# A change to a kernel

A Trainium2 kernel in raw Bass. Each change is traced through the code before it is run; then its result is given, and at the end why.

## The inputs

From the reference program:

~~~python
D_MODEL = 2048
BATCH = 1
SEQ = 256
DEPTH = 1
DEC_BATCH = 8
DEC_SEQ = 4
PAST_LEN = 2048
PAGE_SIZE = 128
N_META = 16
D_CONV = D_MODEL
CONV_W = 3
GLA_HEADS = 4
GLA_DK = D_MODEL // 2 // GLA_HEADS
GLA_DV = D_MODEL // GLA_HEADS
GLA_HK = GLA_HEADS * GLA_DK
GLA_HV = GLA_HEADS * GLA_DV
GATE_RANK = 16
GATE_NORM = 16.0
CHUNK = 64
D_FF = 4 * D_MODEL
ALPHA = (2 * DEPTH) ** 0.25
BETA = (8 * DEPTH) ** -0.25
EPS = 1e-5
SPLITS = (D_CONV, D_CONV, D_CONV, GLA_HK, GLA_HK, GLA_HV, GLA_HV, GATE_RANK, D_MODEL, D_MODEL)
D_IN_PROJ = D_CONV * 3 + GLA_HK * 2 + GLA_HV * 2 + GATE_RANK + D_MODEL * 2
kernel_name = 'gated_conv_gla_hybrid_step'
_drawn_inputs = setup_inputs
def setup_inputs(seed: int = 0) -> dict:
    key = jax.random.key(seed)
    ks = jax.random.split(key, 20)
    f32 = jnp.float32
    n = lambda k, shape, s: jax.random.normal(k, shape, f32) * s
    return {
        'x_prompt': n(ks[0], (BATCH, SEQ, D_MODEL), 1.0),
        'x_sample': n(ks[1], (DEC_BATCH, DEC_SEQ, D_MODEL), 1.0),
        'state_conv': n(ks[2], (DEPTH, DEC_BATCH, CONV_W - 1, D_CONV), 1.0),
        'state_gla': n(ks[3], (DEPTH, DEC_BATCH, GLA_HEADS, GLA_DK, GLA_DV), 1.0),
        'meta': n(ks[4], (N_META, D_MODEL), 1.0),
        'ln_in_w': 1.0 + n(ks[5], (D_MODEL,), 0.02),
        'ln_in_b': n(ks[6], (D_MODEL,), 0.02),
        'w_in': n(ks[7], (DEPTH, D_MODEL, D_IN_PROJ), D_MODEL ** -0.5),
        'conv_w': n(ks[8], (DEPTH, CONV_W, D_CONV), CONV_W ** -0.5),
        'w_a2': n(ks[9], (DEPTH, GATE_RANK, GLA_HK), GATE_RANK ** -0.5),
        'b_a2': n(ks[10], (DEPTH, GLA_HK), 0.1),
        'gn_w': 1.0 + n(ks[11], (DEPTH, GLA_DV), 0.02),
        'w_o': n(ks[12], (DEPTH, D_MODEL, D_MODEL), BETA * D_MODEL ** -0.5),
        'ln1_w': 1.0 + n(ks[13], (DEPTH, D_MODEL), 0.02),
        'ln1_b': n(ks[14], (DEPTH, D_MODEL), 0.02),
        'w1': n(ks[15], (DEPTH, D_MODEL, D_FF), D_MODEL ** -0.5),
        'w2': n(ks[16], (DEPTH, D_FF, D_MODEL), BETA * D_FF ** -0.5),
        'ln2_w': 1.0 + n(ks[17], (DEPTH, D_MODEL), 0.02),
        'ln2_b': n(ks[18], (DEPTH, D_MODEL), 0.02),
    }
def setup_inputs(seed=0):
    import zlib
    import numpy as np
    out = dict(_drawn_inputs(seed))
    spreads = {}
    factors = {'gn_w': 8.0, 'ln1_b': 2.674, 'ln2_w': 2.819, 'ln2_b': 2.841}
    for name, (base, spread) in spreads.items():
        noise = np.random.default_rng([zlib.crc32(name.encode()), seed]).standard_normal(out[name].shape)
        drawn = base * np.exp(spread * noise) if base else spread * noise
        out[name] = __import__('jax').numpy.asarray(drawn.astype(out[name].dtype))
    for name, factor in factors.items():
        out[name] = (out[name] * factor).astype(out[name].dtype)
    return out
~~~

## The kernel

This version passes the check below. Parts that the changes do not touch are left out, as marked.

~~~python
from contextlib import ExitStack
import concourse.bass as bass
from concourse import mybir
F32 = mybir.dt.float32
F32R = mybir.dt.float32r
BF16 = mybir.dt.bfloat16
ALU = mybir.AluOpType
ACT = mybir.ActivationFunctionType
AX_X = mybir.AxisListType.X
P = 128
D = 2048
KT = D // P
META, SEQ = 16, 256
# ... lines 14 to 16 left out
T = PROMPT + DEC
N = T - META
HEADS, DK, DV = 4, 256, 512
DT = DK // P
RANK = 16
FF = 4 * D
CW = 3
EPS = 1e-5
ALPHA = 2.0 ** 0.25
GW = 512
NB = GW // P
UK = 2
UNITS = KT // UK
SLOTS = 4
HG = 8
# ... lines 32 to 35 left out
NTT = N // TT
# ... lines 37 to 39 left out
WG, WA, WGA, WGB = 5 * D, 6 * D, 6 * D + RANK, 7 * D + RANK
P_INW, P_INB, P_LW, P_LB, P_BA, P_GN, P_CW = 0, 16, 32, 48, 64, 72, 76
P_ALL = P_CW + CW * KT
# ... lines 43 to 48 left out
]
BEFORE = [7, 6, 5, 1]
# ... lines 51 to 59 stand in the diff
UPDATE_AFTER = [SLOTS + 3, UNITS, UNITS + 2]
Q_LO = 64
QW = Q_LO + 48
def build(nc, x_prompt, x_sample, state_conv, state_gla, meta, ln_in_w, ln_in_b, w_in, conv_w,
          w_a2, b_a2, gn_w, w_o, ln1_w, ln1_b, w1, w2, ln2_w, ln2_b,
          y_prompt, y_sample, conv_prompt, gla_prompt, conv_sample, gla_sample):
    w_in, w_o, w1, w2 = w_in[0], w_o[0], w1[0], w2[0]
    with ExitStack() as ctx:
        scope = [ctx]
        def sb(name, shape, dt=F32):
            return scope[-1].enter_context(nc.sbuf_tensor(name, shape, dt))
        def sem(name):
            return ctx.enter_context(nc.semaphore(name))
# ... lines 73 to 75 left out
        x_hi = sb("x_hi", [P, KT, T], F32R)
        x_lo = sb("x_lo", [P, KT, T], F32R)
        mix = sb("mix", [P, KT, N])
        ident = sb("ident", [P, P])
        ones = sb("ones", [P, P])
        params = sb("params", [P, P_ALL])
        stats = sb("stats", [P, NTT, KT // NB, 6])
        mv = sb("mv", [P, NTT, 2])
        var = sb("var", [P, NTT])
        neg_mean = sb("neg_mean", [P, NTT])
        rstd = sb("rstd", [P, NTT])
        nbias = sb("nbias", [P, NTT])
        minus_half = sb("minus_half", [P, NTT])
# ... lines 89 to 91 left out
        mask = sb("mask", [P, 8, P], BF16)
        mask2 = sb("mask2", [P, 5, 48], BF16)
# ... lines 94 to 99 stand in the diff
        def phase(alloc):
            with ExitStack() as inner:
# ... lines 102 to 105 left out
        def start_buffers():
            return (sb("xrow", [P, 3, D]), sb("wa1", [P, KT, P]), sb("wa1_parts", [P, KT, WA_W], F32R),
                    sb("a1_low", [RANK, T]), sb("hf", [P, HF_SLOTS, T]), sb("prow", [P, P]), sb("strow", [16, D]),
                    sb("stats_in", [P, 2, 4, 6]), sb("unused", [P, D]), sb("sums", [P, 2]))
        xrow, wa1, wa1_parts, a1_low, hf, prow, strow, stats_in, unused, sums = phase(start_buffers)
        def head_buffers():
            return dict(
                lev=sb("lev", [P, 4, DT, T]), eb=sb("eb", [P, DT, T]), kh=sb("kh", [P, DT, T]),
                bT=sb("bT", [P, DT, T]), qh=sb("qh", [P, DT, CHUNK]), prod=sb("prod", [P, 4, CHUNK]),
# ... lines 115 to 121 stand in the diff
                tails=sb("tails", [P, NB, 18]), ebl=sb("ebl", [P, DT, 11]),
# ... lines 123 to 129 stand in the diff
        tailrow = ktok[0:18, :, :, :].rearrange("p a b c -> p (a b c)")
        def state_parts():
# ... lines 132 to 134 left out
        def tail_buffers():
            return (sb("f_hi", [P, KT, N], F32R), sb("f_lo", [P, KT, N], F32R),
                    sb("pair", [P, 2, NB, N]), sb("diag", [P, 2, NTT, TT]), sb("yrow", [P, NTT, D]),
# ... lines 138 to 147 left out
        gbank = [ctx.enter_context(nc.psum_tensor(f"gbank{n}", [P, 512], F32)) for n in range(4)]
# ... lines 149 to 155 left out
        g_full = [sem(f"g_full{n}") for n in range(4)]
        g_free = [sem(f"g_free{n}") for n in range(4)]
# ... lines 158 to 160 left out
        st_landed = sem("st_landed")
        wa1_landed = sem("wa1_landed")
# ... lines 163 to 178 stand in the diff
        dve_step = sem("dve_step")
        act_step = sem("act_step")
# ... lines 181 to 187 left out
        wa2h_landed = sem("wa2h_landed")
# ... lines 189 to 212 left out
        s0_stored = [sem(f"s0_stored{s}") for s in range(S0_SLOTS)]
        S_final = sem("S_final")
        S_stored = sem("S_stored")
        m_ready = sem("m_ready")
        tail_stored = sem("tail_stored")
# ... lines 218 to 266 left out
        def split_hi(act, g, i, with_k=None):
            s = i % SLOTS
            act.wait_ge(raw_landed[s], landed(g, i))
            if with_k is not None:
                act.wait_ge(k_landed[s], 16 * (2 * with_k + 1 + i // SLOTS))
            if i >= SLOTS:
                act.wait_ge(units_used, (UNITS - 1) * g + i - SLOTS + 1)
            elif not (isinstance(g, int) and g == 0):
                if i < SLOTS - 1:
                    act.wait_ge(units_used, (UNITS - 1) * (g - 1) + i + SLOTS + 1)
                else:
                    act.wait_ge(bank_full, banks_full(g - 1, NB - 1))
            nc.scalar.activation(w_hi[:, s, :, :], raw[:, s, :, :], ACT.Copy).then_inc(hi_ready, 1)
        def split_lo(dve, g, i):
            s = i % SLOTS
            dve.wait_ge(hi_ready, UNITS * g + i + 1)
            nc.vector.tensor_tensor(w_lo[:, s, :, :], raw[:, s, :, :], w_hi[:, s, :, :].bitcast(F32),
                                    ALU.subtract).then_inc(lo_ready, 1)
        def dense_group(pe, g, a_hi, a_lo, cols, operand=None, between=None, after=None, second=None):
            for i in range(UNITS):
                s = i % SLOTS
                pe.wait_ge(lo_ready, SLOTS + UNITS * g + i + 1)
                if operand is not None:
                    pe.wait_ge(*operand(i))
                for n in range(NB):
                    if i == 0:
                        pe.wait_ge(bank_free[n], bank_frees(g - 1))
                    c0, c1 = cols[n]
                    out = bank[n][:, 0:c1 - c0]
                    for kk in range(UK):
                        kt = UK * i + kk
                        if kt == 1 and n == 0 and second is not None:
                            pe.wait_ge(*second)
                        wh, wl = w_hi[:, s, kk, n * P:(n + 1) * P], w_lo[:, s, kk, n * P:(n + 1) * P]
                        nc.tensor.matmul(out, wh, a_hi[:, kt, c0:c1], start=(kt == 0), stop=False)
                        nc.tensor.matmul(out, wh, a_lo[:, kt, c0:c1], start=False, stop=False)
                        last = nc.tensor.matmul(out, wl, a_hi[:, kt, c0:c1], start=False, stop=(kt == KT - 1))
                    if i == UNITS - 1:
                        last.then_inc(bank_full, 1)
                if i < UNITS - 1:
                    last.then_inc(units_used, 1)
                if i == SLOTS - 1 and between is not None:
                    between()
                if after is not None:
                    after(i)
# ... lines 312 to 321 left out
        ALL, OUT, MIX = [(0, T)] * NB, [(META, T)] * NB, [(0, N)] * NB
        CONV = [(CONV0, T)] * NB
        GROUP_COLS = [CONV, OUT[:DT] + ALL[DT:], ALL, CONV, OUT, OUT, OUT, OUT]
        def transpose(out, in_, rows):
            return nc.tensor.transpose(out, in_, ident[0:rows, 0:rows])
        def row_transposes(pe, first, g, free=None):
            for n in range(NB):
                pe.wait_ge(bank_free[n], bank_frees(g))
                for t in range(NTT):
                    if n == 0:
                        pe.wait_ge(*((g_free[t], first(t)) if free is None else free(t)))
# ... lines 333 to 337 left out
        def _(sp):
            sp.dma_start(xrow[0:META, 2, :], x_prompt[0, 2 * P - META:SEQ, :]).then_inc(x_landed[2], 16)
            sp.dma_start(xrow[META:META + DEC, 2, :], x_sample.rearrange("a b d -> (a b) d")).then_inc(x_landed[2], 16)
            sp.dma_start(xrow[0:META, 0, :], meta).then_inc(x_landed[0], 16)
            sp.dma_start(xrow[META:P, 0, 0:D // 2], x_prompt[0, 0:P - META, 0:D // 2]).then_inc(x_landed[0], 16)
            sp.dma_start(xrow[META:P, 0, D // 2:D], x_prompt[0, 0:P - META, D // 2:D]).then_inc(x_half_landed[0], 16)
            sp.dma_start(xrow[:, 1, 0:D // 2], x_prompt[0, P - META:2 * P - META, 0:D // 2]).then_inc(x_landed[1], 16)
            sp.dma_start(xrow[:, 1, D // 2:D], x_prompt[0, P - META:2 * P - META, D // 2:D]).then_inc(x_half_landed[1], 16)
            for src, at, rows in [(ln_in_w, P_INW, 16), (ln_in_b, P_INB, 16), (ln1_w[0], P_LW, 16), (ln1_b[0], P_LB, 16),
# ... lines 347 to 365 stand in the diff
                        sp.wait_ge(lo_ready, UNITS * (HG * h + j) + i + 1)
                        sp.dma_start(raw[:, s, :, 0:DK], w_in[rows, bass.ds(WQ + h * DK, DK)]
                                     .rearrange("(k p) c -> p k c", p=P)).then_inc(raw_landed[s], 16)
                        sp.dma_start(raw[:, s, :, DK:GW], w_in[rows, bass.ds(WK + h * DK, DK)]
                                     .rearrange("(k p) c -> p k c", p=P)).then_inc(k_landed[s], 16)
            with sp.Fori(0, NB) as j:
                load_group(WO_G + j, w_o, 0, j * GW)
# ... lines 373 to 377 left out
            for m, (t, c) in enumerate(PIECES):
                sp.wait_ge(yb_ready, m + 1)
                a, e = t * TT, (t + 1) * TT
                n_prompt = min(e, SEQ) - a
                sp.dma_start(y_prompt[0, a:a + n_prompt, c], yrow[0:n_prompt, t, c]).then_inc(out_stored, 16)
                if n_prompt < TT:
                    sp.dma_start(y_sample.rearrange("a b d -> (a b) d")[:, c],
                                 yrow[n_prompt:TT, t, c]).then_inc(out_stored, 16)
            sp.wait_ge(out_stored, 16 * (D // GW) * (NTT + 1))
            for s in range(S0_SLOTS):
                sp.wait_ge(s0_stored[s], 1 + 16 * HEADS * len(range(s, NSEQ, S0_SLOTS)))
            sp.wait_ge(S_stored, 1 + 16 * HEADS)
# ... lines 390 to 395 stand in the diff
            pe.wait_ge(st_landed, 16)
# ... lines 397 to 426 stand in the diff
                    out = gbank[k][0:w, m * w:(m + 1) * w]
                    for d in range(DT):
                        ks = QK[:, DT + d, c0:c0 + w] if buf is None else lev[:, buf, d, c0:c0 + w]
                        qs = QK[:, d, c0:c0 + w] if buf is None else ks
# ... lines 431 to 473 left out
            def sequences(h, j):
                if j not in PIECE_SEQS:
                    return None
                def after(unit):
                    if unit in READ_AFTER:
                        m = READ_AFTER.index(unit)
                        if m < len(PIECE_SEQS[j]):
                            seq_read(h, PIECE_SEQS[j][m])
                            seq_write(h, PIECE_SEQS[j][m])
                    if j == 7:
                        if unit == 0:
                            o_transposed(h, 0)
                        if unit == 2:
                            o_transposed(h, 1)
                        if unit == 4:
                            pe.wait_ge(tails_ready, h + 1)
                            rows_to_features(h, 0, "tail", (lambda n: gbank[0][0:18, n * P:(n + 1) * P],
                                                            lambda n: tails[:, n, :]), P)
                        if unit == 5:
                            last_chunk(h)
                        if unit == 6:
                            state_update(h, "s2", kt2, vtok[0:16, 2, :])
                return after
            def seq_write(h, i):
                pe.wait_ge(kms_ready, NSEQ * h + i + 1)
# ... lines 499 to 505 stand in the diff
                            pe.wait_ge(g_free[d], g_available(h, d, f"z{d}"))
                            nc.tensor.matmul(gbank[d][:, 0:T], wa2h[:, d * P:(d + 1) * P], a1T[:, :],
                                             start=True, stop=True).then_inc(g_full[d], 1)
# ... lines 509 to 615 left out
        def _(act):
            act.dma_start(strow[:, :], state_conv[0].rearrange("a b d -> (a b) d")).then_inc(st_landed, 16)
            last_rows = xrow[0:T - 2 * P, 2, :]
            act.wait_ge(x_landed[2], 32)
            nc.scalar.activation(unused[0:T - 2 * P, :], last_rows, ACT.Copy, accum_out=sums[0:T - 2 * P, 0:1])\
                .then_inc(sums_ready, 1)
            act.wait_ge(sums_ready, 1)
            nc.scalar.activation(neg_mean[0:T - 2 * P, 2:3], sums[0:T - 2 * P, 0:1], ACT.Copy, scale=-1.0 / D)\
                .then_inc(sums_ready, 1)
# ... lines 625 to 656 stand in the diff
                for n in range(NB):
                    act.wait_ge(bank_full, banks_full(g, n))
                    nc.scalar.activation(dst(n), bank[n][:, 0:dst(n).shape[-1]], func,
                                         scale=(scale if n < DT else 1.0)).then_inc(bank_free[n], 1)
            def normalise(h, c, k, use, rows, summed=None):
                o = gbank[k] if summed is None else summed
                act.wait_ge(g_full[k], g_filled(h, k, use))
                nc.scalar.activation(junk[0:rows, :], o[0:rows, :], ACT.Square,
                                     accum_out=ss[0:rows, c:c + 1]).then_inc(ss_ready, 1)
# ... lines 666 to 669 left out
                nc.scalar.activation(dst, o[0:rows, :], ACT.Copy,
                                     scale=rs[0:rows, c:c + 1]).then_inc(g_free[k], 1)
# ... lines 672 to 677 left out
            def exp_level(h, lv):
                act.wait_ge(dist_ready, 7 * h + lv + 1)
                nc.scalar.activation(lev[:, lv, :, :], lev[:, lv, :, :], ACT.Exp, scale=1.0 / 16).then_inc(exp_ready, 1)
            def state_hi(h, i):
# ... lines 682 to 685 left out
                nc.scalar.activation(s_hi[:, i % 2, :, :], S0[:, s, :, :], ACT.Copy).then_inc(s_hi_ready, 1)
            def store_state(h, i):
                s = i % S0_SLOTS
                act.wait_ge(g_free[2], g_emptied(h, 2, f"d{i}"))
                act.dma_start(gla_sample[0, i, bass.ds(h, 1), :, :].rearrange("o (d p) v -> p (o d) v", p=P),
                              S0[:, s, :, :]).then_inc(s0_stored[s], 16)
            def merged_hi(k):
                act.wait_ge(m_ready, HEADS if k == HEADS - 1 else HEADS - 1)
                nc.scalar.activation(f_hi[:, NB * k:NB * (k + 1), :], mix[:, NB * k:NB * (k + 1), :], ACT.Copy)\
                    .then_inc(fhi_ready, 1)
# ... lines 696 to 702 stand in the diff
                        if j == 7 and i == SLOTS + 1:
                            rows_back(h, 0, "o0T", CHUNK, META, 0)
# ... lines 705 to 708 left out
                        if j == 3 and i < 7:
                            lv = i - SLOTS
                            act.wait_ge(dist_ready, 7 * h + 4 + lv + 1)
                            nc.scalar.activation(lev[:, lv, :, 0:2 * CHUNK], lev[:, lv, :, 0:2 * CHUNK], ACT.Exp,
                                                 scale=1.0 / 16).then_inc(exp_ready, 1)
                    for i in range(SLOTS - 1):
                        split_hi(act, g + 1, i, with_k=(h if j == 0 else None))
                        if j == 7 and i == 1:
                            act.wait_ge(g_full[0], g_filled(h, 0, "tail"))
                            nc.scalar.activation(tailrow, gbank[0][0:18, :], ACT.Copy).then_inc(g_free[0], 1)
                        if final and j == 7 and i == 2:
                            merged_hi(0)
                        if j == 7 and i == 1:
                            act.wait_ge(g_full[3], g_filled(h, 3, "o2"))
                            nc.scalar.activation(o2_low[:, :], gbank[3][Q_LO:QW, :], ACT.Copy).then_inc(o2_low_ready, 1)
# ... lines 724 to 729 left out
                        if j == 1 and i == 1:
                            nc.scalar.activation(eb[:, :, :], bT[:, :, :], ACT.Exp, scale=1.0 / 16).then_inc(eb_ready, 1)
# ... lines 732 to 751 left out
                    if j == 6:
                        for n in range(NB):
                            act.wait_ge(bank_full, banks_full(g, n))
                            nc.scalar.activation(Fs[:, n, :], bank[n][:, 0:N], ACT.Sigmoid)
                            nc.scalar.activation(QK[:, n, 0:N], bank[n][:, 0:N], ACT.Copy).then_inc(bank_free[n], 1)
# ... lines 757 to 762 left out
                    if j == 0:
                        for d in range(DT):
                            act.wait_ge(g_full[d], g_filled(h, d, f"z{d}"))
                            nc.scalar.activation(lev[:, 2, d, :], gbank[d][:, 0:T], ACT.Identity,
                                                 bias=params[:, bass.ds(P_BA + DT * h + d, 1)]).then_inc(g_free[d], 1)
# ... lines 768 to 816 left out
            for i, (a, e) in enumerate(NORM_STEPS):
                act.wait_ge(norm_ready, i + 1)
                for f in range(a, e):
                    last = nc.scalar.activation(mix[:, f, :], mix[:, f, :], ACT.Identity,
                                                bias=params[:, P_LB + f:P_LB + f + 1],
                                                scale=params[:, P_LW + f:P_LW + f + 1])
# ... lines 823 to 855 left out
            nc.scalar.activation(nb_cols[:, :], gbank[3][0:5, 0:N], ACT.Copy).then_inc(nb_cols_ready, 1)
        @block.vector
        def _(dve):
            dve.sem_inc(lo_ready, SLOTS)
            for n in range(NB):
                dve.sem_inc(bank_free[n], 1)
# ... lines 862 to 868 left out
            nc.vector.memset(q_dec[:, :], 0.0).then_inc(const_ready, 1)
            for i, rows in enumerate([P, P]):
                dve.wait_ge(x_landed[i], 16 if i == 1 else 32)
                for q in range(4):
                    if q == 2:
                        dve.wait_ge(x_half_landed[i], 16)
                    last = nc.vector.bn_stats(stats_in[0:rows, i, q, :], xrow[0:rows, i, q * 512:(q + 1) * 512])
                last.then_inc(dve_step, 1)
                dve.wait_ge(dve_step, 2 * i + 2)
                nc.vector.bn_aggr(mv[0:rows, i, :], stats_in[0:rows, i, :, :].rearrange("p q s -> p (q s)"))\
                    .then_inc(dve_step, 1)
                dve.wait_ge(dve_step, 2 * i + 3)
# ... lines 881 to 903 stand in the diff
            def halves(ap, lo, hi, L):
                return ap[:, :, lo:hi].rearrange("p d (b l) -> p d b l", l=2 * L)
            def distance(h, lv, L, hi):
# ... lines 907 to 909 left out
                nc.vector.tensor_tensor(out, b, ref, ALU.subtract).then_inc(dve_step, 1)
# ... lines 911 to 923 left out
            def large_levels(h, c):
# ... lines 925 to 927 left out
                nc.vector.tensor_tensor(tmpA[:, :], gbank[c][:, 0:CHUNK], mask[:, 4, :], ALU.mult).then_inc(g_free[c], 1)
                dve.wait_ge(g_free[c], g_emptied(h, c, f"lev_b{c}"))
                dve.wait_ge(sc1_ready, 3 * h + 3)
                nc.vector.tensor_tensor(att[:, c, :], att[:, c, :], tmpA[:, :], ALU.add).then_inc(att_ready, 1)
            def state_lo(h, i):
                dve.wait_ge(s_hi_ready, NSEQ * h + i + 1)
                nc.vector.tensor_tensor(s_lo[:, i % 2, :, :], S0[:, i % S0_SLOTS, :, :],
                                        s_hi[:, i % 2, :, :].bitcast(F32), ALU.subtract).then_inc(s_lo_ready, 1)
            def seq_state(h, i):
# ... lines 937 to 939 left out
                for d in range(DT):
                    dve.wait_ge(g_full[1 + d], g_filled(h, 1 + d, f"d{i}"))
                    nc.vector.scalar_tensor_tensor(out=S0[:, s, d, :], in0=S0[:, s, d, :],
                                                   scalar=ebl[:, d, 3 + i:4 + i], in1=gbank[1 + d][:, :],
                                                   op0=ALU.mult, op1=ALU.add).then_inc(g_free[1 + d], 1)
            def prompt_state(h, c):
                for d in range(DT):
                    dve.wait_ge(g_full[1 + d], g_filled(h, 1 + d, f"s{c}"))
                    if c == 0:
                        if d == 0:
                            dve.wait_ge(S_stored, 16 * h + 1)
# ... lines 951 to 957 left out
            def merged_lo(k):
                dve.wait_ge(fhi_ready, k + 1)
                kk = slice(NB * k, NB * (k + 1))
                nc.vector.tensor_tensor(f_lo[:, kk, :], mix[:, kk, :], f_hi[:, kk, :].bitcast(F32), ALU.subtract)\
                    .then_inc(f_ready, 1)
            def head(h, final=False):
                step = [0]
                def link(ins):
                    ins.then_inc(dve_step, 1)
                    step[0] += 1
# ... lines 968 to 974 stand in the diff
                        if j in PIECE_SEQS and i == UPDATE_AFTER[0]:
# ... lines 976 to 1213 left out
            def last_sum(j):
                for n in range(NB):
                    dve.wait_ge(bank_full, banks_full(w2_group(LAST_B, j), n))
                    nc.vector.tensor_tensor(stage[:, n, :], mix[:, bass.ds(NB * j + n, 1), :], bank[n][:, 0:N],
                                            ALU.add).then_inc(bank_free[n], 1)
# ... lines 1219 to 1244 left out
            dve.wait_ge(row_scale, 4)
# ... lines 1246 to 1249 left out
            nc.vector.tensor_tensor(nb_parts[0:TT, :, 1], nbias[0:TT, :], nb_parts[0:TT, :, 0].bitcast(F32),
                                    ALU.subtract).then_inc(nb_parts_ready, 1)
            dve.wait_ge(row_scaled, NTT * NB)
            for m, (t, c) in enumerate(PIECES):
                y = yrow[0:TT, t, c]
                dve.wait_ge(shift_full, m + 1)
                nc.vector.scalar_tensor_tensor(out=y, in0=y, scalar=rstd[0:TT, t:t + 1],
                                               in1=shift_bank[m % len(shift_bank)][0:TT, :],
                                               op0=ALU.mult, op1=ALU.add).then_inc(yb_ready, 1)
        @block.gpsimd
        def _(pool):
# ... lines 1261 to 1263 left out
                pstep[0] += 1
                pool.wait_ge(pool_seq, pstep[0])
# ... lines 1266 to 1293 stand in the diff
            rights = []
            for m, L in enumerate(LEVELS):
# ... lines 1296 to 1299 left out
            for m, L in enumerate(LEVELS):
# ... lines 1301 to 1314 left out
            for rows in groups:
                last = nc.gpsimd.affine_select(out=rows, in_=rows, compare_op=ALU.is_ge, fill=0.0, base=0,
                                               pattern=[[-DSEQ, NSEQ]], channel_multiplier=1)
            seq(last)
            for rows in groups:
                last = nc.gpsimd.affine_select(out=rows, in_=rows, compare_op=ALU.is_ge, fill=0.0, base=DSEQ - 1,
# ... lines 1321 to 1326 stand in the diff
                s = i % S0_SLOTS
                per = len(range(s, NSEQ, S0_SLOTS))
                pool.wait_ge(s0_stored[s], 16 * (per * h + i // S0_SLOTS) + 1)
                pool.dma_start(S0[:, s, :, :], state_gla[0, i, bass.ds(h, 1), :, :]
# ... lines 1331 to 1337 left out
            def deviation(h, c, rows):
                pool.wait_ge(ss_ready, 3 * h + c + 1)
                alone(pool)
                nc.gpsimd.tensor_scalar(ms[0:rows, c:c + 1], ss[0:rows, c:c + 1], 1.0 / DV, EPS, ALU.mult, ALU.add)\
                    .then_inc(ms_ready, 1)
                pool.wait_ge(ms_ready, 3 * h + c + 1)
# ... lines 1344 to 1350 stand in the diff
                alone(pool)
                nc.gpsimd.tensor_copy(ebl[:, :, 0:2], eb[:, :, CHUNK - 1:2 * CHUNK:CHUNK])
                nc.gpsimd.tensor_copy(ebl[:, :, 2:11], eb[:, :, PROMPT - 1:T:DSEQ]).then_inc(ebl_ready, 1)
                pool.wait_ge(bank_free[NB - 1], bank_frees(HG * h + 1))
# ... lines 1355 to 1367 left out
                nc.gpsimd.tensor_tensor(kh[:, :, :], kh[:, :, :], QK[:, DT:2 * DT, :], ALU.mult).then_inc(qk_pool, 1)
                nc.gpsimd.tensor_tensor(qh[:, :, :], QK[:, 0:DT, CHUNK:2 * CHUNK], eb[:, :, CHUNK:2 * CHUNK], ALU.mult)\
                    .then_inc(qk_pool, 1)
                nc.gpsimd.tensor_tensor(q_dec[:, 0:DT * 48].rearrange("p (d c) -> p d c", c=48)[:, :, 0:META],
                                        QK[:, 0:DT, 2 * CHUNK:PROMPT],
                                        eb[:, :, 2 * CHUNK:PROMPT], ALU.mult).then_inc(qk_pool, 1)
                q = tmpA[:, 0:DT * DEC].rearrange("p (d t) -> p d t", t=DEC)
                nc.gpsimd.tensor_tensor(q, QK[:, 0:DT, PROMPT:T], eb[:, :, PROMPT:T], ALU.mult).then_inc(q_step, 1)
# ... lines 1376 to 1378 left out
                def columns(d, at):
                    flat, step = q_parts[:, d, :, :].rearrange("p a b -> p (a b)"), QW + DSEQ
                    first, end = at + META, at + META + m * step
# ... lines 1382 to 1400 left out
                nc.gpsimd.tensor_tensor(kst[:, :, DEC:2 * DEC], kh[:, :, PROMPT:T], kst[:, :, 0:DEC].bitcast(F32),
                                        ALU.subtract).then_inc(qk_pool, 1)
                pool.wait_ge(bank_free[NB - 1], bank_frees(HG * h + 2))
# ... lines 1404 to 1503 left out
~~~

## The check

Each version is built for the chip and then run in the instruction-level simulator with its race detector on. The run must end, and the outputs must be finite and agree with the reference within bounds. A version can fail by a data race, a semaphore race, a deadlock, NaN or inf, wrong values, a read of memory that it has not written, or a refusal by the build. The simulator fills memory that was never written with NaN and refuses most reads of bytes that still belong to an earlier tile.

## Change 1, to the kernel above

~~~diff
--- before.py
+++ after.py
@@ -51,9 +51,12 @@
 X_BANKS = 3
 X_FIRST = [1, 1, 0]
 HF_SLOTS = 4
+X_LEAD = 6
+GATE_AFTER = {1: range(0, 4), 2: range(4, 6), 3: range(6, 8), 4: range(8, 10), 5: range(10, 12), 6: range(12, KT)}
 WA_LO = 32
 WA_W = WA_LO + RANK
 S0_SLOTS = 3
+WARM_FIRST, WARM_NEXT = 48, 6
 PIECE_SEQS = {5: [0, 1, 2], 6: [3, 4, 5], 7: [6, 7]}
 SPLIT_AFTER = [SLOTS, SLOTS + 1, SLOTS + 3]
 READ_AFTER = [SLOTS - 1, SLOTS, SLOTS + 2]
@@ -94,6 +97,7 @@
         segmask = sb("segmask", [P, NSEQ])
         carry = sb("carry", [P, T], BF16)
         a1T = sb("a1T", [RANK, T])
+        wa2h = sb("wa2h", [RANK, DK])
         stT = sb("stT", [P, KT, NSEQ * 2])
         q_dec = sb("q_dec", [P, (DT - 1) * 48 + QW])
         q_parts = sb("q_parts", [P, DT, NSEQ, QW], F32R)
@@ -115,7 +119,6 @@
                 ktok=sb("ktok", [P, 2, DT, P]), kst=sb("kst", [P, DT, 96], F32R), vst=sb("vst", [P, NB, 96], F32R),
                 V=sb("V", [P, NB, T]), F=sb("F", [P, NB, N]), kt2=sb("kt2", [16, DT, P]),
                 kstk=sb("kstk", [96, DT, P]), kms=sb("kms", [96, 2, DT, P], F32R), tmpA=sb("tmpA", [P, CHUNK]),
-                wa2h=sb("wa2h", [RANK, DK]),
                 onT=sb("onT", [P, NB, N]), QK=sb("QK", [P, NB, T]), A=sb("A", [P, NB, T]), B=sb("B", [P, NB, T]),
                 vtok=sb("vtok", [P, 3, DV]), vstk=sb("vstk", [96, DV], F32R), att=sb("att", [P, 3, CHUNK]),
                 S=sb("S", [P, DT, DV]), S0=sb("S0", [P, S0_SLOTS, DT, DV]), uD=sb("uD", [P, NB, NSEQ, 6]),
@@ -123,7 +126,7 @@
                 ss=sb("ss", [P, 3]), rs=sb("rs", [P, 3]), ms=sb("ms", [P, 3]))
         hb = phase(head_buffers)
         lev, eb, kh, bT, qh, prod, ktok, kst, vst = (hb[k] for k in "lev eb kh bT qh prod ktok kst vst".split())
-        V, Fs, kt2, kstk, kms, tmpA, wa2h, onT, QK = (hb[k] for k in "V F kt2 kstk kms tmpA wa2h onT QK".split())
+        V, Fs, kt2, kstk, kms, tmpA, onT, QK = (hb[k] for k in "V F kt2 kstk kms tmpA onT QK".split())
         A, B, vtok, vstk, att, S, S0, uD = (hb[k] for k in "A B vtok vstk att S S0 uD".split())
         tails, ebl, ss, rs, ms = (hb[k] for k in "tails ebl ss rs ms".split())
         junk = prod[:, :, :].rearrange("p a b -> p (a b)")
@@ -163,16 +166,16 @@
         row_stats = sem("row_stats")
         row_pow = sem("row_pow")
         row_scale = sem("row_scale")
-        row_done = sem("row_done")
-        middle_rows_done = sem("middle_rows_done")
         sums_ready = sem("sums_ready")
         var_ready = sem("var_ready")
         const_ready = sem("const_ready")
         ident_ready = sem("ident_ready")
+        ones_ready = sem("ones_ready")
         x_hi_ready = sem("x_hi_ready")
-        x_lo_ready = [sem("x_lo_ready_even"), sem("x_lo_ready_odd")]
+        x_lo_ready = sem("x_lo_ready")
         wa1_split = sem("wa1_split")
         a1_low_ready = sem("a1_low_ready")
+        rows_ready = [sem(f"rows_ready{i}") for i in range(3)]
         pool_seq = sem("pool_seq")
         pool_head = sem("pool_head")
         masks_ready = sem("masks_ready")
@@ -347,19 +350,23 @@
                                   (b_a2[0], P_BA, 8), (gn_w[0], P_GN, 4)]:
                 sp.dma_start(prow[at:at + rows, :], src.rearrange("(r c) -> r c", c=P)).then_inc(prow_landed, 16)
             sp.dma_start(prow[P_CW:P_ALL, :], conv_w[0].rearrange("w (r c) -> (w r) c", c=P)).then_inc(prow_landed, 16)
-            sp.dma_start(wa1[:, :, :], w_in[:, WA:WA + P].rearrange("(k p) c -> p k c", p=P)).then_inc(wa1_landed, 16)
             def load_unit(u, slot, src):
                 sp.wait_ge(lo_ready, u + 1)
                 alone(sp)
                 sp.dma_start(raw[:, slot, :, :], src.rearrange("(k p) c -> p k c", p=P))\
                     .then_inc(raw_landed[slot], 16)
-            def load_group(g, w, row0, col):
+            def load_group(g, w, row0, col, before_third=None):
                 for i in range(UNITS):
+                    if i == 2 and before_third is not None:
+                        before_third()
                     load_unit(UNITS * g + i, i % SLOTS, w[bass.ds(row0 + i * UK * P, UK * P), bass.ds(col, GW)])
+            def load_wa1():
+                sp.dma_start(wa1[:, :, :], w_in[:, WA:WA + P].rearrange("(k p) c -> p k c", p=P))\
+                    .then_inc(wa1_landed, 16)
             for h in range(HEADS):
                 for j, first in enumerate([CC, None, WV, CX, CB, WGA, WG, WGB]):
                     if first is not None:
-                        load_group(HG * h + j, w_in, 0, first + h * GW)
+                        load_group(HG * h + j, w_in, 0, first + h * GW, load_wa1 if h == 0 and j == 0 else None)
                         continue
                     for i in range(UNITS):
                         s, rows = i % SLOTS, slice(i * UK * P, (i + 1) * UK * P)
@@ -390,6 +397,11 @@
             sp.wait_ge(tail_stored, 1 + 32 * HEADS)
         @block.tensor
         def _(pe):
+            def keep_clock(count):
+                for _ in range(count):
+                    nc.tensor.matmul(gbank[2][:, 0:P], ones[:, :], ones[:, :], start=True, stop=True)
+            pe.wait_ge(ones_ready, 1)
+            keep_clock(WARM_FIRST)
             pe.wait_ge(ident_ready, 1)
             pe.wait_ge(prow_landed, 16 * 7)
             transpose(gbank[0][:, 0:P_ALL], prow[0:P_ALL, :], P_ALL).then_inc(g_full[0], 1)
@@ -397,30 +409,40 @@
             for k in range(KT):
                 last = transpose(gbank[1][:, 16 * k:16 * k + 16], strow[:, k * P:(k + 1) * P], 16)
             last.then_inc(g_full[1], 1)
-            for k in range(KT + HF_SLOTS):
-                if k < KT:
-                    n = k % X_BANKS
-                    if X_FIRST[n] + k // X_BANKS > 0:
-                        pe.wait_ge(g_free[n], X_FIRST[n] + k // X_BANKS)
-                    for i, rows in enumerate([P, P, T - 2 * P]):
-                        if k == 0:
-                            pe.wait_ge(*[(row_done, 1), (middle_rows_done, 1), (row_done, 2)][i])
-                        last = transpose(gbank[n][:, i * P:i * P + rows], xrow[0:rows, i, k * P:(k + 1) * P], rows)
-                    last.then_inc(g_full[n], 1)
-                if k >= HF_SLOTS:
-                    kt = k - HF_SLOTS
-                    if kt == 0:
-                        pe.wait_ge(wa1_split, 2)
-                    pe.wait_ge(x_lo_ready[kt % 2], kt // 2 + 1)
-                    high = (gbank[3][0:RANK, 0:T], wa1_parts[:, kt, 0:RANK], x_lo[:, kt, :])
-                    both = (gbank[3][0:WA_W, 0:T], wa1_parts[:, kt, :], x_hi[:, kt, :])
-                    if kt == 0:
-                        nc.tensor.matmul(*both, start=True, stop=False)
-                        nc.tensor.matmul(*high, start=False, stop=False)
-                    else:
-                        nc.tensor.matmul(*high, start=False, stop=False)
-                        last = nc.tensor.matmul(*both, start=False, stop=(kt == KT - 1))
-            last.then_inc(g_full[3], 1)
+            keep_clock(WARM_NEXT)
+            def x_transposed(k):
+                n = k % X_BANKS
+                if X_FIRST[n] + k // X_BANKS > 0:
+                    pe.wait_ge(g_free[n], X_FIRST[n] + k // X_BANKS)
+                for i, rows in enumerate([P, P, T - 2 * P]):
+                    if k == 0:
+                        pe.wait_ge(rows_ready[i], 1)
+                    if k == KT // 2:
+                        pe.wait_ge(rows_ready[i], 2)
+                    last = transpose(gbank[n][:, i * P:i * P + rows], xrow[0:rows, i, k * P:(k + 1) * P], rows)
+                last.then_inc(g_full[n], 1)
+            def gate_rank(kt):
+                if kt == 0:
+                    pe.wait_ge(wa1_split, 2)
+                pe.wait_ge(x_lo_ready, kt + 1)
+                high = (gbank[3][0:RANK, 0:T], wa1_parts[:, kt, 0:RANK], x_lo[:, kt, :])
+                both = (gbank[3][0:WA_W, 0:T], wa1_parts[:, kt, :], x_hi[:, kt, :])
+                if kt == 0:
+                    nc.tensor.matmul(*both, start=True, stop=False)
+                    nc.tensor.matmul(*high, start=False, stop=False)
+                else:
+                    nc.tensor.matmul(*high, start=False, stop=False)
+                    last = nc.tensor.matmul(*both, start=False, stop=(kt == KT - 1))
+                    if kt == KT - 1:
+                        last.then_inc(g_full[3], 1)
+            def start_step(unit):
+                for k in (UK * unit + X_LEAD, UK * unit + X_LEAD + 1):
+                    if k < KT:
+                        x_transposed(k)
+                for k in GATE_AFTER.get(unit, ()):
+                    gate_rank(k)
+            for k in range(X_LEAD):
+                x_transposed(k)
             def level(h, k, c, c0, w, entries, use):
                 pe.wait_ge(g_free[k], g_available(h, k, use))
                 for m, buf in enumerate(entries):
@@ -499,7 +521,11 @@
                 state_update(h, f"d{i}", kms[:, i % 2, :, :], vstk[:, :])
             for h in range(HEADS):
                 for j in range(HG):
-                    dense_group(pe, HG * h + j, x_hi, x_lo, GROUP_COLS[j], after=sequences(h, j))
+                    if h == 0 and j == 0:
+                        dense_group(pe, 0, x_hi, x_lo, GROUP_COLS[0], after=start_step,
+                                    operand=lambda i: (x_lo_ready, UK * (i + 1)))
+                    else:
+                        dense_group(pe, HG * h + j, x_hi, x_lo, GROUP_COLS[j], after=sequences(h, j))
                     if j == 0:
                         pe.wait_ge(wa2h_landed, 16 * (h + 1))
                         for d in range(DT):
@@ -625,32 +651,38 @@
             act.wait_ge(sums_ready, 2)
             nc.scalar.activation(unused[0:T - 2 * P, :], last_rows, ACT.Square, bias=neg_mean[0:T - 2 * P, 2:3],
                                  accum_out=sums[0:T - 2 * P, 1:2]).then_inc(sums_ready, 1)
-            def normalise_rows(i, rows, count):
-                act.wait_ge(row_scale, count)
-                nc.scalar.activation(xrow[0:rows, i, :], xrow[0:rows, i, :], ACT.Identity, bias=nbias[0:rows, i:i + 1],
-                                     scale=rstd[0:rows, i:i + 1]).then_inc(row_done, 1)
-            normalise_rows(0, P, 1)
+            def normalise_half(i, q):
+                c = slice(q * (D // 2), (q + 1) * (D // 2))
+                nc.scalar.activation(xrow[:, i, c], xrow[:, i, c], ACT.Identity, bias=nbias[:, i:i + 1],
+                                     scale=rstd[:, i:i + 1]).then_inc(rows_ready[i], 1)
+            act.wait_ge(row_scale, 1)
+            normalise_half(0, 0)
+            normalise_half(0, 1)
             act.wait_ge(g_full[0], 1)
             nc.scalar.activation(params[:, :], gbank[0][:, 0:P_ALL], ACT.Copy).then_inc(g_free[0], 1)
-            normalise_rows(2, T - 2 * P, 2)
+            split_hi(act, 0, 0)
             act.wait_ge(g_full[1], 1)
             nc.scalar.activation(stT[:, :, :], gbank[1][:, 0:16 * KT], ACT.Copy).then_inc(g_free[1], 1)
-            act.wait_ge(wa1_landed, 16)
-            act.wait_ge(const_ready, 1)
-            nc.scalar.activation(wa1_parts[:, :, 0:RANK], wa1[:, :, 0:RANK], ACT.Copy).then_inc(wa1_split, 1)
             act.wait_ge(g_free[0], 1)
-            for k in range(KT):
-                n = k % X_BANKS
-                act.wait_ge(g_full[n], X_FIRST[n] + k // X_BANKS + 1)
-                if k >= HF_SLOTS:
-                    act.wait_ge(x_lo_ready[k % 2], (k - HF_SLOTS) // 2 + 1)
-                nc.scalar.activation(hf[:, k % HF_SLOTS, :], gbank[n][:, 0:T], ACT.Identity,
-                                     bias=params[:, P_INB + k:P_INB + k + 1],
-                                     scale=params[:, P_INW + k:P_INW + k + 1]).then_inc(g_free[n], 1)
-                if k in (KT // 2, KT - 1):
-                    split_hi(act, 0, k // (KT - 1))
-            for i in range(2, SLOTS):
-                split_hi(act, 0, i)
+            for i in range(UNITS):
+                for k in (UK * i, UK * i + 1):
+                    n = k % X_BANKS
+                    act.wait_ge(g_full[n], X_FIRST[n] + k // X_BANKS + 1)
+                    if k >= HF_SLOTS:
+                        act.wait_ge(x_lo_ready, k - HF_SLOTS + 1)
+                    nc.scalar.activation(hf[:, k % HF_SLOTS, :], gbank[n][:, 0:T], ACT.Identity,
+                                         bias=params[:, P_INB + k:P_INB + k + 1],
+                                         scale=params[:, P_INW + k:P_INW + k + 1]).then_inc(g_free[n], 1)
+                if i == 0:
+                    act.wait_ge(row_scale, 2)
+                    act.wait_ge(rows_ready[1], 1)
+                    normalise_half(1, 1)
+                else:
+                    split_hi(act, 0, i)
+                if i == 2:
+                    act.wait_ge(wa1_landed, 16)
+                    act.wait_ge(const_ready, 1)
+                    nc.scalar.activation(wa1_parts[:, :, 0:RANK], wa1[:, :, 0:RANK], ACT.Copy).then_inc(wa1_split, 1)
             act.wait_ge(g_full[3], 1)
             nc.scalar.activation(a1_low[:, :], gbank[3][WA_LO:WA_W, 0:T], ACT.Copy).then_inc(a1_low_ready, 1)
             def evacuate(g, dst, func, scale=1.0):
@@ -696,7 +728,7 @@
             def head(h, final=False):
                 for j in range(HG):
                     g = HG * h + j
-                    for i in range(SLOTS, UNITS):
+                    for i in range(UNITS if g == 0 else SLOTS, UNITS):
                         split_hi(act, g, i, with_k=(h if j == 1 else None))
                         if j in PIECE_SEQS and i in SPLIT_AFTER[:len(PIECE_SEQS[j])]:
                             state_hi(h, PIECE_SEQS[j][SPLIT_AFTER.index(i)])
@@ -881,23 +913,28 @@
                 nc.vector.tensor_scalar(var[0:rows, i:i + 1], mv[0:rows, i, 1:2], EPS, None, ALU.add)
                 nc.vector.tensor_scalar(neg_mean[0:rows, i:i + 1], mv[0:rows, i, 0:1], -1.0, None, ALU.mult)\
                     .then_inc(row_stats, 1)
+            def normalise_half(i, rows, q):
+                c = slice(q * (D // 2), (q + 1) * (D // 2))
+                nc.vector.tensor_scalar(xrow[0:rows, i, c], xrow[0:rows, i, c], neg_mean[0:rows, i:i + 1],
+                                        rstd[0:rows, i:i + 1], ALU.add, ALU.mult).then_inc(rows_ready[i], 1)
+            dve.wait_ge(row_pow, 2)
+            normalise_half(2, T - 2 * P, 0)
             dve.wait_ge(row_pow, 3)
-            nc.vector.tensor_scalar(xrow[:, 1, :], xrow[:, 1, :], mv[:, 1, 0:1], rstd[:, 1:2], ALU.subtract, ALU.mult)\
-                .then_inc(middle_rows_done, 1)
-            for k in range(KT):
-                n = k % X_BANKS
-                dve.wait_ge(g_free[n], X_FIRST[n] + k // X_BANKS + 1)
-                nc.vector.tensor_copy(x_hi[:, k, :], hf[:, k % HF_SLOTS, :]).then_inc(x_hi_ready, 1)
-                if k % 2 == 0:
+            normalise_half(1, P, 0)
+            normalise_half(2, T - 2 * P, 1)
+            for i in range(UNITS):
+                for k in (UK * i, UK * i + 1):
+                    n = k % X_BANKS
+                    dve.wait_ge(g_free[n], X_FIRST[n] + k // X_BANKS + 1)
+                    nc.vector.tensor_copy(x_hi[:, k, :], hf[:, k % HF_SLOTS, :]).then_inc(x_hi_ready, 1)
                     dve.wait_ge(x_hi_ready, k + 1)
                     nc.vector.tensor_tensor(x_lo[:, k, :], hf[:, k % HF_SLOTS, :], x_hi[:, k, :].bitcast(F32),
-                                            ALU.subtract).then_inc(x_lo_ready[0], 1)
-                if k == 0:
+                                            ALU.subtract).then_inc(x_lo_ready, 1)
+                split_lo(dve, 0, i)
+                if i == 2:
                     dve.wait_ge(wa1_split, 1)
                     nc.vector.tensor_tensor(wa1_parts[:, :, WA_LO:WA_W], wa1[:, :, 0:RANK],
                                             wa1_parts[:, :, 0:RANK].bitcast(F32), ALU.subtract).then_inc(wa1_split, 1)
-            for i in range(SLOTS):
-                split_lo(dve, 0, i)
             dve.wait_ge(a1_low_ready, 1)
             nc.vector.tensor_tensor(a1T[:, :], gbank[3][0:RANK, 0:T], a1_low[:, :], ALU.add).then_inc(g_free[3], 1)
             dve.wait_ge(g_free[3], 1)
@@ -968,7 +1005,7 @@
                     dve.wait_ge(dve_step, STEP0 + HS * h + step[0])
                 for j in range(HG):
                     g = HG * h + j
-                    for i in range(SLOTS, UNITS):
+                    for i in range(UNITS if g == 0 else SLOTS, UNITS):
                         split_lo(dve, g, i)
                         if j in PIECE_SEQS and i in SPLIT_AFTER[:len(PIECE_SEQS[j])]:
                             state_lo(h, PIECE_SEQS[j][SPLIT_AFTER.index(i)])
@@ -1266,28 +1303,9 @@
             seq(nc.gpsimd.memset(ident[:, :], 0.0))
             nc.gpsimd.affine_select(out=ident[:, :], in_=ident[:, :], compare_op=ALU.not_equal, fill=1.0, base=0,
                                     pattern=[[-1, P]], channel_multiplier=1).then_inc(ident_ready, 1)
-            nc.gpsimd.memset(ones[:, :], 1.0)
+            nc.gpsimd.memset(ones[:, :], 1.0).then_inc(ones_ready, 1)
             seq(nc.gpsimd.memset(minus_half[:, :], -0.5))
-            for m, (i, rows) in enumerate([(0, P), (2, T - 2 * P), (1, P)]):
-                if i == 2:
-                    pool.wait_ge(sums_ready, 3)
-                    nc.gpsimd.tensor_scalar(var[0:rows, 2:3], sums[0:rows, 1:2], 1.0 / D, EPS, ALU.mult, ALU.add)\
-                        .then_inc(var_ready, 1)
-                    pool.wait_ge(var_ready, 1)
-                else:
-                    pool.wait_ge(row_stats, i + 1)
-                nc.gpsimd.tensor_tensor(rstd[0:rows, i:i + 1], var[0:rows, i:i + 1], minus_half[0:rows, 0:1], ALU.pow)\
-                    .then_inc(row_pow, 1)
-                if i != 1:
-                    pool.wait_ge(row_pow, m + 1)
-                    nc.gpsimd.tensor_tensor(nbias[0:rows, i:i + 1], neg_mean[0:rows, i:i + 1], rstd[0:rows, i:i + 1],
-                                            ALU.mult).then_inc(row_scale, 1)
-            for started in (*s0_stored, S_stored, tail_stored):
-                pool.sem_inc(started, 1)
-            for k in range(1, KT, 2):
-                pool.wait_ge(x_hi_ready, k + 1)
-                nc.gpsimd.tensor_tensor(x_lo[:, k, :], hf[:, k % HF_SLOTS, :], x_hi[:, k, :].bitcast(F32), ALU.subtract)\
-                    .then_inc(x_lo_ready[1], 1)
+            pool.dma_start(wa2h[:, :], w_a2[0, :, 0:DK]).then_inc(wa2h_landed, 16)
             seq(nc.gpsimd.memset(mask[:, :, :], 0.0))
             nc.gpsimd.affine_select(out=mask[:, 0, :], in_=mask[:, 0, :], compare_op=ALU.not_equal, fill=1.0, base=0,
                                     pattern=[[-1, P]], channel_multiplier=1)
@@ -1321,6 +1339,23 @@
                                                pattern=[[DSEQ, NSEQ]], channel_multiplier=-1)
             last.then_inc(masks_ready, 1)
             pool.wait_ge(masks_ready, 1)
+            for m, (i, rows) in enumerate([(0, P), (2, T - 2 * P), (1, P)]):
+                if i == 2:
+                    pool.wait_ge(sums_ready, 3)
+                    nc.gpsimd.tensor_scalar(var[0:rows, 2:3], sums[0:rows, 1:2], 1.0 / D, EPS, ALU.mult, ALU.add)\
+                        .then_inc(var_ready, 1)
+                    pool.wait_ge(var_ready, 1)
+                else:
+                    pool.wait_ge(row_stats, i + 1)
+                nc.gpsimd.tensor_tensor(rstd[0:rows, i:i + 1], var[0:rows, i:i + 1], minus_half[0:rows, 0:1], ALU.pow)\
+                    .then_inc(row_pow, 1)
+                if i != 2:
+                    pool.wait_ge(row_pow, m + 1)
+                    nc.gpsimd.tensor_tensor(nbias[0:rows, i:i + 1], neg_mean[0:rows, i:i + 1], rstd[0:rows, i:i + 1],
+                                            ALU.mult).then_inc(row_scale, 1)
+            for started in (*s0_stored, S_stored, tail_stored):
+                pool.sem_inc(started, 1)
+            pool.wait_ge(x_lo_ready, KT)
             pool.wait_ge(const_ready, 1)
             pool.wait_ge(g_free[3], 1)
             def load_state(h, i):
@@ -1344,7 +1379,8 @@
                 nc.gpsimd.tensor_tensor(rs[0:rows, c:c + 1], ms[0:rows, c:c + 1], minus_half[0:rows, 0:1], ALU.pow)\
                     .then_inc(rs_ready, 1)
             for h in range(HEADS):
-                pool.dma_start(wa2h[:, :], w_a2[0, :, bass.ds(h * DK, DK)]).then_inc(wa2h_landed, 16)
+                if h > 0:
+                    pool.dma_start(wa2h[:, :], w_a2[0, :, bass.ds(h * DK, DK)]).then_inc(wa2h_landed, 16)
                 for i in range(S0_SLOTS):
                     load_state(h, i)
                 pool.wait_ge(eb_ready, h + 1)
~~~

### Trace

1. Diff order.
- Constants: `X_LEAD`, `GATE_AFTER`, `WARM_FIRST`, `WARM_NEXT`.
- `wa2h` leaves the head buffers and is allocated right after `a1T`.
- Semaphores: `row_done` and `middle_rows_done` go, `ones_ready` and `rows_ready[3]` come, `x_lo_ready` becomes one semaphore.
- SP: the `wa1` load moves before the third unit of group 0.
- PE: `keep_clock` on `gbank[2]`; x transposes and gate matmuls are woven into group 0; `dense_group` 0 gets an `operand` wait and `after=start_step`.
- ACT: rows normalised in halves, all eight `split_hi(0, i)` in the start, and `head` skips them.
- DVE: halves of rows 1 and 2, all `x_lo`, all eight `split_lo(0, i)` before `a1T`; `head` skips them.
- Pool: `ones_ready`, early `wa2h` DMA for h = 0, row statistics after the masks, odd `x_lo` removed, wait `x_lo_ready` ≥ 16, `wa2h` DMA in the loop only for h > 0.

2. Do the warm-up matmuls read or overwrite anything live? `pe.wait_ge(ones_ready, 1)` follows the memset of `ones`. The output is `gbank[2][:, 0:P]`, 128 fp32 columns in one bank. The next user is `x_transposed(2)` with `X_FIRST[2]` = 0, also on PE, and the Trainium skill (TensorE page) says matmuls complete in program order. ACT reads only after `g_full[2]` ≥ 1, which k = 2 raises. No conflict.

3. Are row statistics ready? Pool order is i = 0, 2, 1, giving `row_pow` 1, 2, 3. `row_scale` rises for i = 0 and then i = 1. ACT waits `row_scale` 1 for rows 0 and 2 for rows 1. DVE waits `row_pow` 2 for rows 2 (`neg_mean` column 2 came from ACT, and Pool passed `sums_ready` 3 first) and `row_pow` 3 for rows 1. The halves split at column 1024, which is tile 8. PE waits `rows_ready[i]` ≥ 1 at k = 0 and ≥ 2 at k = 8. For i = 1 the two increments come from DVE and ACT, but ACT waits `rows_ready[1]` ≥ 1 before its own, so each value has one meaning.

4. Can the new weave deadlock? PE first does k = 0..5. k = 3 needs `g_free[0]` ≥ 2, from ACT k = 0. ACT k = 4 needs `x_lo_ready` 1, from DVE. Unit 0 needs `lo_ready` 5 and `x_lo_ready` 2; DVE gives both in its trip 0, as `split_hi(0, 0)` was issued early. After unit 0 come k = 6, 7. After unit 1 come k = 8, 9, whose `rows_ready[1]` 2 is from ACT trip 0, then `gate_rank(0..3)`, needing `wa1_split` 2. That comes from ACT and DVE trip 2, which need transposes 4 and 5, `wa1` and raw unit 2; SP loads unit 2 after `wa1`, with `lo_ready` ≥ 3 already met by the initial 4. Middle trip: `split_hi(0, 4)` wants `units_used` ≥ 1, given by unit 0. After unit 6, `gate_rank(12..15)` wants `x_lo_ready` 16; k = 14, 15 were transposed after unit 4 and ACT's `split_hi(0, 6)` wants only `units_used` 3. Unit 7 wants `lo_ready` 12, from `split_lo(0, 7)`, whose hi half needs `units_used` 4. It all advances.

5. Are slots reused safely? `split_lo(0, 4)` rewrites `w_lo` slot 0 after `hi_ready` 5, which ACT gave only after `units_used` 1. SP's raw unit 4 waits `lo_ready` 5, that is `split_lo(0, 0)` done. `hf` slot k % 4 is rewritten after `x_lo_ready` k − 3. Those hold.

6. `gbank[3]` accumulation: kt = 0 starts with `both` over 48 partitions, and then `high` adds on 16. Dense matmuls and transposes between them go to other tensors, `bank[n]` and `gbank[0..2]`. `g_full[3]` is raised at kt = 15. Sound.

7. Removed orders around `a1T`. Who writes it: DVE, after its loop,
`dve.wait_ge(a1_low_ready, 1)` and `nc.vector.tensor_tensor(a1T[:, :], gbank[3][0:RANK, 0:T], a1_low[:, :], ALU.add).then_inc(g_free[3], 1)`.
Who reads it: PE after group 0 of head 0,
`pe.wait_ge(wa2h_landed, 16 * (h + 1))`, `pe.wait_ge(g_free[d], g_available(h, d, f"z{d}"))`, then `nc.tensor.matmul(gbank[d][:, 0:T], wa2h[...], a1T[:, :], ...)`.
What orders them? Before the change there were two paths. The `wa2h` DMA was issued after Pool's `pool.wait_ge(g_free[3], 1)`, so `wa2h_landed` 16 implied the `a1T` write. And DVE issued `split_lo(0, 4..7)` in `head`, after its own `dve.wait_ge(g_free[3], 1)`, so `lo_ready` 12 for unit 7 implied it too.

8. Do both still exist? The `wa2h` DMA for h = 0 now sits right after the memset of `minus_half`, with no wait on `g_free[3]`. All eight `split_lo(0, i)` now stand before `dve.wait_ge(a1_low_ready, 1)`, so `lo_ready` 12 says nothing of `a1T`. Both paths are gone.

9. Does another wait close it? Candidates on PE before the z matmul are these.
- `x_lo_ready` ≥ 16: DVE, before `a1T`.
- `bank_free[n]` at i = 0 of group 0: the initial increments.
- `g_free[0]` and `g_free[1]`: in the start these rise for params or `stT` and the x tiles, 7 and 6 times, all by ACT ahead of its `act.wait_ge(g_full[3], 1)`. The body of `g_available` is left out, but nothing else printed raises these two before z0 and z1, so no reachable value can contain the DVE add.
- `g_free[3]`: PE does not wait for it here, and `start_step` does not either.

The z matmul's wait list is printed in full. So after `gate_rank(15)` PE runs unit 7 (24 matmuls) and goes straight to reading `a1T`, while ACT must copy `a1_low` and DVE must add. Nothing but time separates the write from the read. If PE came first it would read unwritten bytes, but unit 7's length probably lets the write land first; the missing order remains on any timing.

10. Remaining places. ACT's `head` may now evacuate group 0 without an order after DVE's read of `a1_low`, whose space is shared with head buffers; the printed sizes place `a1_low` near `kstk` and `kms`, which are not written that early, so this is minor. Pool's head-buffer writes still wait `g_free[3]` ≥ 1. Space: `wa2h` adds 1 KiB to the start phase, while the head phase, the larger of the printed ones, keeps its sum. The `ones` and `wa2h` operands are fp32 SBUF, legal for PE and DMA.

11. Weighing: the weave, banks and slots hold. The fault is the DVE write and PE read of `a1T` left without any semaphore between them, since the two indirect orders were both moved away. With the race detector on, the forecast is a data race on `a1T`; a read of unwritten memory is the second possibility, on a schedule where PE is quick.

Verdict before the run: it fails with a data race (chance of passing: 6 in 100).

### Result

The version failed with a data race.

~~~text
RaceCondition: Single-core race (core 0)
READ(a1T) without proper synchronization with prior op WRITE(a1T) which is DVE instruction #67, but this READ is only synchronized with DVE instructions through #66.
Prior Instruction I-13123 : DVE TensorTensor wait:S[a1_low_ready]>=1 out=[dt.float32@a1T_set:[[304, 16], [1, 304]]] in=[dt.float32@gbank3_set:[[512, 16], [1, 304]], dt.float32@a1_low_set:[[304, 16], [1, 304]]] op=AluOpType.add  update:S[g_free3]++1
Current Instruction I-1580 :  PE Matmult wait:S[g_free0]>=7 out=[dt.float32@gbank0_set:[[512, 128], [1, 304]]] in=[dt.float32@a1T_set:[[304, 16], [1, 304]], dt.float32@wa2h_set:[[256, 16], [1, 128]]] start_tensor_calc=True stop_tensor_calc=True tile_size=(32, 128) tile_position=(0, 0)  update:S[g_full0]++1
~~~

## Trying a fix

Steps 7 to 9 found this fault. The prior operation, DVE instruction #67, is the `a1T` add that raises `g_free3`. The PE matmul reading it carries only `g_free0` >= 7 and is ordered with DVE through #66. PE needs `g_free[3]` >= 1 before z0.

~~~diff
--- before.py
+++ after.py
@@ -528,4 +528,6 @@
                         dense_group(pe, HG * h + j, x_hi, x_lo, GROUP_COLS[j], after=sequences(h, j))
                     if j == 0:
+                        if h == 0:
+                            pe.wait_ge(g_free[3], 1)
                         pe.wait_ge(wa2h_landed, 16 * (h + 1))
                         for d in range(DT):
~~~

The add itself raises `g_free[3]`, so both z matmuls follow the write. No cycle arises: DVE needs `a1_low_ready`, ACT needs `g_full[3]`, and PE raises that before unit 7. Later fills of `gbank[3]` follow this wait on PE. The remaining risk is the ACT evacuation of group 0 against the read of `a1_low`; the printed sizes put that buffer under `kstk` and `kms`, likely written only after Pool passes `g_free[3]`. A pass is expected. Chance of passing: 87 in 100.

The patched version passed the check.

With PE's wait the simulator reports no race; the patched version was not run on a chip. The wait cures the fault. It adds the order that the read of `a1T` needs: PE starts head 0's z matmuls only after the `a1T` add. The patch adds no order between DVE's read of `a1_low` and an ACT evacuation of group 0, since PE raises that group's `bank_full` before the new wait. The lines of that evacuation are left out, and the forecast's view of when `kstk` and `kms` are written guesses at left-out lines too.

## Why change 1 failed

The rule comes from the Trainium skill (the big-picture page): engines run in parallel and synchronise only through semaphores. A wait covers a write if its count cannot be reached without an increment that is ordered at or after that write. Before the change, `lo_ready` from the late splits and the late `wa2h` DMA each gave that cover. On a chip there is no order here either; PE could read unwritten or partial bytes if DVE were late.

The trace in hindsight. Steps 7 to 9 decided it, and the seven `g_free[0]` increments of step 9 agree with the message. Step 9 left open the left-out body of `g_available`, which the message settles for d = 0.

Step 10's remark on `a1_low`, which shares its space with head buffers, rests on left-out lines. The pass shows that the race detector found no conflict there, but not whether a left-out wait or the addresses prevent it.

To carry over. When work that increments a counter is moved ahead of another access on its engine, or a DMA is issued before a wait it used to follow, list every conflicting access on other engines that relied on that counter or DMA to come after it. For each, find an order that still covers it, or add a wait.
